# A change to a kernel

A Trainium2 kernel in Tile. Each change is traced through the code before it is run; then its result is given, and at the end why.

## The inputs

From the reference program:

~~~python
D_MODEL = 1024
BATCH = 1
SEQ = 256
DEPTH = 1
HEAD_DIM = 64
N_HEADS_FOX = 8
N_HEADS_MOBA = 8
FOX_WIDTH = N_HEADS_FOX * HEAD_DIM
MOBA_WIDTH = N_HEADS_MOBA * HEAD_DIM
MIX_WIDTH = FOX_WIDTH + MOBA_WIDTH
IN_WIDTH = 3 * FOX_WIDTH + 3 * MOBA_WIDTH + N_HEADS_FOX
Q_BLOCK = 128
MOBA_BLOCK = 256
MOBA_TOPK = 3
MOBA_Q_CHUNK = 64
NUM_BUCKETS = 32
MAX_DISTANCE = 128
N_EXPERTS = 32
TOP_K = 4
D_EXPERT = D_MODEL
SWIGLU_LIMIT = 7.0
SWIGLU_ALPHA = 1.702
EXPERT_ROW_BLOCK = 128
RMS_EPS = 1e-6
D_FF = 2816
F_GROUPS = 4
F_GROUP_CH = 128
F_WIDTH = F_GROUPS * F_GROUP_CH
DA_HEADS = 4
DA_HEAD_DIM = 64
DA_V_DIM = 2 * DA_HEAD_DIM
QK_WIDTH = DA_HEADS * 2 * DA_HEAD_DIM
V_WIDTH = DA_HEADS * DA_V_DIM
GATE_WIDTH = 2 * D_MODEL
IN_WIDTH_2 = F_WIDTH + 2 * QK_WIDTH + V_WIDTH + GATE_WIDTH
REL_BUCKETS = 32
REL_MAX_DIST = 128
NORM_EPS = 1e-6
SUBLN_EPS = 1e-5
_drawn_inputs = setup_inputs
def setup_inputs(seed=0):
    out = dict(first_inputs(seed))
    for name, value in second_inputs(seed + 1).items():
        if name != "x":
            out[name + "_2"] = value
    return out
def setup_inputs(seed=0):
    import zlib
    import numpy as np
    out = dict(_drawn_inputs(seed))
    spreads = {}
    factors = {'g_post_ffn': 3.39,
     'b_router': 2.841,
     'b_gate_up': 8.0,
     'b_down': 8.0,
     'ffn1_norm_2': 6.884,
     'mix_norm_2': 4.402,
     'lambda_q2_2': 37.52,
     'lambda_k2_2': 200.0,
     'subln_g_2': 179.325,
     'ffn2_norm_2': 29.562,
     'final_norm_2': 22.516,
     'rel_bias_2': 7.101,
     'lambda_k1_2': 4.118}
    for name, (base, spread) in spreads.items():
        noise = np.random.default_rng([zlib.crc32(name.encode()), seed]).standard_normal(out[name].shape)
        drawn = base * np.exp(spread * noise) if base else spread * noise
        out[name] = jnp.asarray(drawn.astype(out[name].dtype))
    for name, factor in factors.items():
        out[name] = (out[name] * factor).astype(out[name].dtype)
    return out
~~~

## The kernel

This version passes the check below. Parts that the changes do not touch are left out, as marked.

~~~python
import numpy as np
from contextlib import ExitStack
import concourse.bass as bass
import concourse.tile as tile
from concourse import mybir
import concourse._compat as _compat
def _quiet(msg, *args, **kwargs):
    pass
_compat.warn_once_per_call_stack = _quiet
_compat.log.warn_once_per_call_stack = _quiet
try:
    bass.log.warn_once_per_call_stack = _quiet
# ... lines 13 to 16 left out
BF = mybir.dt.bfloat16
# ... lines 18 to 22 left out
PSUM = bass.MemoryType.PSUM
AX = mybir.AxisListType
T, D, KD = 256, 1024, 8
NE, SL = 32, 64
# ... lines 27 to 39 left out
def _consts():
    p = np.arange(128)
    ident = np.eye(128)
# ... lines 43 to 50 left out
    c1 = np.concatenate([ident, ones, iota, sel3, sel4], axis=1).astype(np.float32)
# ... lines 52 to 78 left out
def build(tc, A, out, dbg=None):
# ... lines 80 to 83 left out
    keep = ctx.enter_context(tc.tile_pool(name="keep", bufs=1))
# ... lines 85 to 101 left out
    ident, ones, iota, sel3 = c1[:, 0:128], c1[:, 128:256], c1[:, 256:384], c1[:, 384:416]
    sel4 = c1[:, 416:424]
    def V(name, j=None):
        a, b = _V[name]
        return vecs[:, a:b] if j is None else vecs[:, a + j:a + j + 1]
# ... lines 107 to 109 left out
    for n, js in (("ada", (0,)), ("win", (0,)), ("ada", (1,)), ("win", (1,)), ("ada", (2, 3)), ("small", ()),
                  ("win", (2, 5)), ("bexp", ()), ("ada", (4,)), ("win", (3,)), ("ada", (5, 6)), ("win", (4,)),
                  ("ada", (7,)), ("wout", (0,)), ("ada", (8, 9)), ("wout", (1,)), ("ada", (10, 11))):
        for j in js:
# ... lines 114 to 118 left out
    for e in range(NE):
        for j in range(4):
            add(("gu", e, j), A["w_gate_up"][e, 256 * j:256 * j + 256, :].rearrange("(k p) f -> p k f", p=128))
        for j in range(2):
            add(("dn", e, j), A["w_down"][e, 512 * j:512 * j + 512, :].rearrange("(k p) f -> p k f", p=128))
    def plan_ffn(n):
        for c in range(11):
            add((n, "gu", c), A[n + "_gu"][c])
            if c % 2 == 0:
                k0 = 2 * c
                nk = min(4, NFF - k0)
                add((n, "dn", c // 2), A[n + "_wd"][128 * k0:128 * (k0 + nk), :].rearrange("(k p) f -> p k f", p=128),
# ... lines 131 to 142 left out
    tiles = {}
# ... lines 144 to 146 left out
    second_e = index["dn", 1, 0]
    def fill():
        while state["issued"] < len(plan):
            i = state["issued"]
            key, src, cols, parts = plan[i]
            if src is None:
# ... lines 153 to 155 left out
            free = [(state["done"].get(c, 0) if c is not None else -1, r, n)
                    for r, rg in enumerate(rings[:1 if i >= first2 else 2 if i >= last_e else 4 if i >= second_e else 5])
                    for n, c in enumerate(rg["slots"]) if c is None or c in state["done"]]
# ... lines 159 to 176 left out
    def chunk(key):
        return tiles[index[key]]
# ... lines 179 to 183 left out
    def split(pool, src, shape, tag, bufs, pattern=None):
        hi = pool.tile(shape, F32R, name=tag + "h", bufs=bufs)
        lo = pool.tile(shape, F32R, name=tag + "l", bufs=bufs)
        nc.scalar.activation(hi, src, AF.Copy)
        nc.vector.tensor_tensor(lo, src, hi.bitcast(F32), op=OP.subtract)
        return hi, lo
    class Stream:
# ... lines 191 to 193 left out
        def _make(self, n, eng=None):
            while self.made < min(n, len(self.pieces)):
# ... lines 196 to 198 left out
                src = view(chunk(key) if key else None)
# ... lines 200 to 206 left out
                nc.scalar.activation(dh, src, AF.Copy)
# ... lines 208 to 216 left out
        def ahead(self, n=None, eng=None):
            self._make(self.used + (self.bufs - 1 if n is None else n), eng)
# ... lines 219 to 247 left out
    pa = fa.enter_context(tc.tile_pool(name="pa", bufs=1, side="right"))
    fs = ExitStack()
    ps = fs.enter_context(tc.tile_pool(name="psa", bufs=2, space=PSUM))
# ... lines 251 to 257 left out
    rest, tri = early[:, 0:1536], early[:, 1536:2048]
    strict = pa.tile([128, 128], F32, name="strict")
    oh = pa.tile([32, 384], F32, name="st", bufs=2)
# ... lines 261 to 277 left out
    for q in range(4):
        for key, cuts in ((("ada", q), (0, 2048, 3072, 4096)), (("win", 0), (1024 * q, 1024 * q + 1024)),
                          (("win", 1), (1024 * q, 1024 * q + 1024))):
            for a, b in zip(cuts, cuts[1:]):
                nc.sync.dma_start(chunk(key)[:, a:b], A[key[0]][key[1]][:, a:b])
# ... lines 283 to 292 left out
    def csb_half(c):
        p = ps.tile([128, 512], F32, name="mm")
        for i in range(4):
            nc.tensor.matmul(p[:, 128 * i:128 * i + 128], lhsT=sg[:, 4 * c + i:4 * c + i + 1].to_broadcast([128, 128]),
                             rhs=ident, start=True, stop=True, skip_group_check=True)
# ... lines 298 to 301 left out
    def ada_cols(j, i, col):
        w = chunk(("ada", j))[:, 2048 + 1024 * i:3072 + 1024 * i]
# ... lines 304 to 308 left out
    def ada_rows(j, r, tag="sc"):
        w = chunk(("ada", j))
# ... lines 311 to 316 left out
        if r == 0:
            ada_row[0] = pa.tile([128, 256], F32, name="row", bufs=1)
            nc.scalar.activation(ada_row[0], p, AF.Copy)
        else:
            nc.vector.tensor_add(ada_row[0], ada_row[0], p)
    def ada_sum(n, dst, b, row=None, tag="sc", bufs=2):
        row = ada_row.pop(0) if row is None else row
# ... lines 324 to 371 left out
    def high(k):
        ht[k] = pa.tile([128, T], F32, name="sq", bufs=3)
        nc.scalar.activation(ht[k], xr[:, k], AF.Identity, bias=mod[:, k:k + 1], scale=gm[:, k:k + 1])
        nc.scalar.activation(hh[:, k], ht[k], AF.Copy)
# ... lines 376 to 399 left out
    def moba_table():
# ... lines 401 to 404 left out
        tb = pa.tile([8, 384], F32, name="st", bufs=2)
        nc.vector.tensor_copy(tb, pb)
        tbd = dram.tile([16, 8, 384], F32, name="tbd")
        nc.sync.dma_start(tbd[:, :, :].rearrange("p h c -> h p c"), tb[:, None, :].to_broadcast([8, 16, 384]))
# ... lines 409 to 413 left out
    def moba_mask(i):
        b = biasM[:, 2 * i:2 * i + 2]
        nc.gpsimd.tensor_tensor(b, b, mask[:, None, :].to_broadcast([128, 2, T]), op=OP.add)
# ... lines 417 to 422 left out
    def proj_tile(st, p, bh, bl, kk=KD, ahead=True):
        for h in range(kk // 4):
            wh, wl = st.get()
# ... lines 426 to 429 left out
            if ahead:
                st.ahead()
    def proj_tok(st, p, bh, bl, between=None):
        for k in range(KD):
            if between:
                between(k)
            wh, wl = st.get()
# ... lines 437 to 439 left out
            st.ahead()
        return p
    bg = keep.tile([128, 3072], BF, name="bg")
    def expert_bias(i):
        b = chunk(("bexp",)) if i < 8 else None
        s, r = zip(*((slice(384 * j, 384 * j + 384), rest[:, 384 * (j % 4):384 * (j % 4) + 384])
                     for j in (i, i - 1, i - 3)))
        if i < 8:
            nc.scalar.activation(bg[0:96, s[0]], b[0:96, s[0]], AF.Copy)
            nc.gpsimd.tensor_tensor(r[0][0:64], b[0:64, s[0]], bg[0:64, s[0]], op=OP.subtract)
        if 1 <= i < 9:
            nc.scalar.activation(bg[0:64, s[1]], r[1][0:64], AF.Copy)
            nc.gpsimd.tensor_tensor(r[1][0:32], r[1][0:32], bg[0:32, s[1]], op=OP.subtract)
        if i >= 3:
            nc.vector.tensor_copy(bg[0:32, s[2]], r[2][0:32])
        if i == 7:
            release(("bexp",))
    def q_tile(n, j):
        p = ps.tile([128, T], F32, name="mm")
        proj_tile(ws, p, hh, hl)
        nc.scalar.activation(qT[n][:, j], p, AF.Copy, scale=0.125)
# ... lines 461 to 465 left out
    for j in range(2):
        nc.vector.tensor_copy(kT["a"][:, 2 * j:2 * j + 2], first[2 + j])
        nc.scalar.activation(qT["a"][:, 2 * j:2 * j + 2], first[j], AF.Copy, scale=0.125)
# ... lines 469 to 474 left out
    az = pa.tile([32, T], F32, name="sq", bufs=3)
# ... lines 476 to 479 left out
    nc.vector.scalar_tensor_tensor(az, z, -1.0, z, op0=OP.mult, op1=OP.max)
    nc.scalar.activation(az, az, AF.Exp, scale=-1.0)
    nc.vector.tensor_scalar(az, az, 1.0, None, op0=OP.add)
    nc.scalar.activation(az, az, AF.Ln)
    nc.vector.scalar_tensor_tensor(z, z, 0.0, az, op0=OP.min, op1=OP.subtract)
    def cum_of(hd):
        cum[hd] = pf8.tile([32, T], F32R, name="cumS", bufs=2)
        nc.scalar.activation(cum[hd], cum["A"], AF.Copy, scale=sel32[0:32, hd:hd + 1])
    def forget_a():
        p = ps.tile([128, 2, 32], F32, name="sc", bufs=2)
        for tt in range(2):
            nc.tensor.transpose(p[:, tt], z[:, 128 * tt:128 * tt + 128], ident[0:32, 0:32])
        nc.vector.tensor_copy(lfT, p)
    def forget_b():
# ... lines 494 to 500 left out
        nc.scalar.activation(hi, pc, AF.Copy)
# ... lines 502 to 507 left out
    def between(k):
        if k == 3:
            forget_a()
        if k == 5:
            forget_b()
        if k:
            expert_bias(k - 1)
    for tt, p in enumerate(proj_tok(ws, [ps.tile([128, 512], F32, name="mm") for _ in range(2)], hh, hl, between)):
# ... lines 516 to 551 left out
    def trans(h):
        s, _ = PT[h]
        pt = ps.tile([128, 384], F32, name="pt", bufs=1)
        for i in range(3):
            nc.tensor.transpose(pt[:, 128 * i:128 * i + 128], s[:, 128 * i:128 * i + 128], ident)
        st_[h] = pa.tile([128, 384], F32, name="st", bufs=2)
        if h % 2 or h > 7:
            nc.scalar.activation(st_[h], pt, AF.Copy)
        else:
            nc.vector.tensor_copy(st_[h], pt)
    def pv(h):
        n, hd = head(h)
        _, sm = PT.pop(h)
        st = st_.pop(h)
# ... lines 566 to 571 left out
        nc.tensor.matmul(pm_[:, 0, o], lhsT=st[:, 0:128], rhs=v[:, 0], start=True, stop=True, skip_group_check=True)
        nc.tensor.matmul(pm_[:, 1, o], lhsT=st[:, 128:256], rhs=v[:, 0], start=True, stop=False,
                         skip_group_check=True)
        nc.tensor.matmul(pm_[:, 1, o], lhsT=st[:, 256:384], rhs=v[:, 1], start=False, stop=True,
# ... lines 576 to 578 left out
    def mixT(j, tag="sc", bufs=2):
        _, mx = pmix.pop(j)
        pt = ps.tile([128, T], F32, name=tag, bufs=bufs)
        for i in range(2):
            nc.tensor.transpose(pt[:, 128 * i:128 * i + 128], mx[:, i], ident)
        nc.scalar.activation(mh[:, j], pt, AF.Copy)
# ... lines 585 to 660 left out
    def along(dst, col, tag="sc", bufs=2, cs=(0, 1)):
        for c in cs:
            p = ps.tile([128, 512], F32, name=tag, bufs=bufs)
            for i in range(4):
                nc.tensor.matmul(p[:, 128 * i:128 * i + 128], lhsT=col[:, 4 * c + i:4 * c + i + 1].to_broadcast(
                    [128, 128]), rhs=ident, start=True, stop=True, skip_group_check=True)
            if dst[0] is None or c and dst[1] is None:
                dst[c] = p
            elif len(dst) == 2:
                nc.scalar.activation(dst[c], p, AF.Copy)
            else:
                for i in range(2):
                    nc.scalar.activation(dst[2 * c + i], p[:, 256 * i:256 * i + 256], AF.Copy)
# ... lines 674 to 683 left out
    for h in range(8, 17):
# ... lines 685 to 711 left out
        if h == 14:
            lgc = pa.tile([128, NE], F32, name="lgc")
            p = ps.tile([128, NE], F32, name="sc", bufs=2)
            for k in range(KD):
                nc.tensor.matmul(p, lhsT=mod[:, 24 + k:25 + k].to_broadcast([128, 128]), rhs=wr[:, k], start=(k == 0),
# ... lines 717 to 741 left out
    def ada_last(r, i):
        w = chunk(("ada", 10 + r))
# ... lines 744 to 773 left out
    def turned(tt, src):
        for c in range(2):
            p = flip[tt, c] = ps.tile([128, 4, 128], F32, name=("mm", "vv")[tt], bufs=2)
            for i in range(4):
                k = 4 * c + i
                nc.tensor.transpose(p[:, i], src[:, tt, 128 * k:128 * k + 128], ident)
    def taken(tt, eng):
        for c in range(2):
            d, p = xT[:, 4 * c:4 * c + 4, 128 * tt:128 * tt + 128], flip.pop((tt, c))
            if eng[c] == "a":
                nc.scalar.activation(d, p, AF.Copy)
# ... lines 785 to 850 left out
    for i in range(2):
        nc.scalar.activation(rows[i], pa_[:, 256 * i:256 * i + 256], AF.Copy)
# ... lines 853 to 872 left out
    nc.vector.tensor_scalar(posm, mk, -BIG, BIG, op0=OP.mult, op1=OP.add)
    h2_rows(0)
    nc.vector.tensor_tensor(posm, posm, pp, op=OP.add)
    S0 = lgk[:, 4:8].rearrange("p (a b) e -> p a (b e)", a=2)
    for tt in range(2):
        nc.vector.tensor_scalar(S0[:, tt], iota[:, 0:SL], posm[:, tt, 0:1], None, op0=OP.is_equal)
    h2_rows(1)
    dump("h2t", h2t)
    nc.vector.tensor_copy(cnt[:, 0:NE], pcnt)
    nc.vector.tensor_reduce(cnt[:, NE:NE + 1], pcnt, axis=AX.X, op=OP.max)
    turned(1, xt)
    taken(1, "aa")
    dump("x1", xT)
    pm = ps.tile([128, 4, 2], F32, name="mix", bufs=1)
    for i in range(4):
        nc.tensor.matmul(pm[:, i], lhsT=rows[i // 2][:, 128 * (i % 2):128 * (i % 2) + 128], rhs=sel4[:, 0:2], start=True,
                         stop=True, skip_group_check=True)
    p = ps.tile([128, 4, 128], F32, name="pt", bufs=1)
    for tt in range(2):
        for k in range(KD):
            nc.tensor.matmul(p[:, k % 4, 64 * (k // 4):64 * (k // 4) + 64], lhsT=h2t[:, tt, 128 * k:128 * k + 128],
                             rhs=S0[:, tt], start=(tt + k == 0), stop=(tt == 1), skip_group_check=True)
    nc.vector.tensor_add(m_, pm, b_)
    nc.vector.tensor_mul(gtf, mod[:, 40:48], V("g_post_ffn"))
    dump("posm", posm)
    fa.close()
    keep2 = ctx.enter_context(tc.tile_pool(name="keep2", bufs=1, side="right", reuse_waits="tile"))
    fm = ExitStack()
    pe = fm.enter_context(tc.tile_pool(name="pe", bufs=1, side="right", reuse_waits="tile"))
    xe = pe.tile([128, 4, 128], F32, name="xe", bufs=2)
    nc.scalar.activation(xe, p, AF.Copy)
    fs.close()
    ps = fm.enter_context(tc.tile_pool(name="pse", bufs=1, space=PSUM, reuse_waits="tile"))
    big = ExitStack()
    pacc = big.enter_context(tc.tile_pool(name="pacc", bufs=1, space=PSUM, side="right", reuse_waits="tile"))
    acc2 = [pacc.tile([128, 2, T], F32, name=f"acc{i}") for i in range(4)]
    acc = [acc2[k // 2][:, k % 2] for k in range(KD)]
    sel = pe.tile([128, NE], BF, name="sel")
    nc.vector.tensor_copy(sel, sel3)
    def slots(e, r, pair=None, S=None):
        z, nb = ("z", 1) if r else ("", 2)
        po = posm[:, :, e]
        if r:
            po = pe.tile([128, 2], F32, name="poz")
            nc.vector.tensor_scalar(po, posm[:, :, e], float(-(32 + SL * r)), None, op0=OP.add)
        made, S = S, pe.tile([128, 2, SL], F32, name="S" + z, bufs=nb) if S is None else S
        if r or e % 2 == 0:
            pair = pe.tile([128, 2, 128], F32, name="Sg" + z, bufs=nb)
        c = slice(0, 128) if r else slice(SL * (e % 2), SL * (e % 2) + SL)
        for tt in range(2):
            if made is None:
                nc.vector.tensor_scalar(S[:, tt], iota[:, 0:SL], po[:, tt:tt + 1], None, op0=OP.is_equal)
            nc.vector.tensor_scalar(pair[:, tt, c], iota[:, c], po[:, tt:tt + 1], gate[:, tt, e:e + 1],
                                    op0=OP.is_equal, op1=OP.mult)
        return S, pair
    def gather(S, pool=None):
        p = ps.tile([128, 512], F32, name="rot", bufs=1)
        for tt in range(2):
            for h in range(2):
                nc.tensor.matmul(p[64 * h:64 * h + 64], lhsT=S[:, tt], rhs=h2t[:, tt, 512 * h:512 * h + 512],
                                 start=(tt == 0), stop=(tt == 1), skip_group_check=True)
        x = pool.tile([128, 512], F32, name="xg") if pool else pe.tile([128, 512], F32, name="glu", bufs=1)
        nc.scalar.activation(x, p, AF.Copy)
# ... lines 936 to 946 stand in the diff
        w = pl8.tile([128, D], F32, name="wz", bufs=1)
        nc.gpsimd.dma_start(w, src)
        return w
    def gate_up(e, xe, pg, pl_, js, r=0):
        lse = sel[0:96, e:e + 1].to_broadcast([96, SL])
        for j in js:
            w = None if r else chunk(("gu", e, j)).rearrange("p (k f) -> p k f", k=2)
            for i, p in enumerate((pg, pl_)):
                if j == 0:
                    for hf in range(2):
                        c = 1024 * i + 512 * hf
                        nc.tensor.matmul(p[64 * hf:64 * hf + 64], lhsT=lse, rhs=bg[0:96, c:c + 512], start=True,
                                         stop=False, skip_group_check=True)
                for kk in range(2):
                    k = 2 * j + kk
                    if r:
                        wk = again(A["w_gate_up"][e, 128 * k:128 * k + 128, 1024 * i:1024 * i + 1024])
                    else:
                        wk = w[:, kk, 1024 * i:1024 * i + 1024]
                    x = xe[:, k % 4, 64 * (k // 4):64 * (k // 4) + 64]
                    for hf in range(2):
                        nc.tensor.matmul(p[64 * hf:64 * hf + 64], lhsT=x, rhs=wk[:, 512 * hf:512 * hf + 512],
                                         start=False, stop=(k == KD - 1), skip_group_check=True)
    def act(pg, pl_, r=0):
        g = pe.tile([128, 512], F32, name="glu", bufs=1)
        nc.vector.tensor_scalar(g, pg, 7.0, None, op0=OP.min)
        s = pe.tile([128, 512], F32, name="sig", bufs=1)
        nc.scalar.activation(s, g, AF.Sigmoid, scale=1.702)
        nc.vector.tensor_mul(s, g, s)
        l = pe.tile([128, 512], F32, name="yz" if r else "lin", bufs=1)
        for c in (slice(0, 256), slice(256, 512)):
            nc.vector.tensor_scalar(l[:, c], pl_[:, c], 7.0, -7.0, op0=OP.min, op1=OP.max)
            nc.vector.scalar_tensor_tensor(l[:, c], l[:, c], 1.0, s[:, c], op0=OP.add, op1=OP.mult)
        return l
    def actT(a, t):
        p = ps.tile([128, 4, 128], F32, name="rot", bufs=1)
        for j in range(4):
            nc.tensor.transpose(p[:, j], a[:, 128 * j:128 * j + 128], ident)
        for j in (0, 2):
            nc.scalar.activation(t[:, j:j + 2], p[:, j:j + 2], AF.Copy)
        return t
    def down_bias(e, py):
        lse = sel[0:96, e:e + 1].to_broadcast([96, SL])
        for oh_ in range(2):
            c = 2048 + 512 * oh_
            nc.tensor.matmul(py[64 * oh_:64 * oh_ + 64], lhsT=lse, rhs=bg[0:96, c:c + 512], start=True, stop=False,
                             skip_group_check=True)
        return py
    def down(e, py, at, r=0):
        for c in range(2):
            w = None if r else chunk(("dn", e, c)).rearrange("p (k f) -> p k f", k=4)
            for j in range(4):
                if r:
                    wk = again(A["w_down"][e, 512 * c + 128 * j:512 * c + 128 * j + 128, :])
                else:
                    wk = w[:, j]
                for oh_ in range(2):
                    nc.tensor.matmul(py[64 * oh_:64 * oh_ + 64], lhsT=at[:, j, 64 * c:64 * c + 64],
                                     rhs=wk[:, 512 * oh_:512 * oh_ + 512], start=False, stop=(c == 1 and j == 3),
                                     skip_group_check=True)
        if r:
            y = pe.tile([128, 512], F32, name="yz", bufs=1)
            nc.scalar.activation(y, py, AF.Copy)
            return y
        o = 64 * (e % 2)
        if e == NE - 1:
            for c in (slice(0, 128), slice(128, 512)):
                nc.vector.tensor_copy(pair["y"][o:o + 64, c], py[0:64, c])
        else:
            nc.scalar.activation(pair["y"][o:o + 64, 0:512], py[0:64], AF.Copy)
        nc.vector.tensor_copy(pair["y"][o:o + 64, 512:1024], py[64:128])
    pair = {}
    def combine2(y, s, ks):
        for k in ks:
            nc.tensor.matmul(acc[k], lhsT=y[:, 128 * k:128 * k + 128], rhs=s, start=False, stop=False,
                             skip_group_check=True)
    def combine(y, s):
        for dd in range(4):
            for oh_ in range(2):
                nc.tensor.matmul(acc[4 * oh_ + dd], lhsT=y[64 * oh_:64 * oh_ + 64, 128 * dd:128 * dd + 128],
                                 rhs=s[64 * oh_:64 * oh_ + 64, :], start=False, stop=False, skip_group_check=True)
    def slots_q(e, n, shape, tag, g=None):
        po = pe.tile([128, 2], F32, name="poz", bufs=1)
        nc.vector.tensor_scalar(po, posm[:, :, e], -64.0, None, op0=OP.add)
        S = pe.tile(shape, F32, name=tag, bufs=1)
        for tt in range(2):
            nc.vector.tensor_scalar(S[:, tt, 0:32 * n].rearrange("p (g s) -> p g s", g=n),
                                    iota[:, None, 0:32].to_broadcast([128, n, 32]), po[:, tt:tt + 1],
                                    None if g is None else gate[:, tt, e:e + 1], op0=OP.is_equal,
                                    **({} if g is None else {"op1": OP.mult}))
        return S
    def gather_q(e, xe, p):
        S = slots_q(e, 1, [128, 2, SL], "Sz")
        for tt in range(2):
# ... lines 1041 to 1047 stand in the diff
        nc.scalar.activation(xe, p[:, 1], AF.Copy)
    def gate_up_q(e, x, p, ks):
        lse = sel[0:96, e:e + 1].to_broadcast([96, 32])
        for k in ks:
            w = chunk(("gu", e, max(k, 0) // 2)).rearrange("p (k f) -> p k f", k=2)
            for g in range(4):
                c = slice(512 * g, 512 * g + 512)
                if k < 0:
                    nc.tensor.matmul(p[32 * g:32 * g + 32], lhsT=lse, rhs=bg[0:96, c], start=True, stop=False,
                                     skip_group_check=True)
                else:
                    nc.tensor.matmul(p[32 * g:32 * g + 32], lhsT=x(k), rhs=w[:, k % 2, c], start=False,
                                     stop=(k == KD - 1), skip_group_check=True)
    def act_q(p, l):
        g = pe.tile([128, 512], F32, name="glu", bufs=1)[0:64]
        nc.vector.tensor_scalar(g, p[0:64], 7.0, None, op0=OP.min)
        s = pe.tile([128, 512], F32, name="sig", bufs=1)[0:64]
        nc.scalar.activation(s, g, AF.Sigmoid, scale=1.702)
# ... lines 1066 to 1119 stand in the diff
        pk = pl8.tile([128, T], I32, name="pk")
        pq = pl8.tile([128, 2], I32, name="pq")
        nc.gpsimd.dma_start(pk, bass.AP(tensor=A["pos"].tensor, offset=A["pos"].offset, ap=[[0, 128], [1, T]]))
        nc.gpsimd.dma_start(pq, A["pos"].rearrange("(a p) -> p a", p=128))
        bscr["b"] = bucket = pl8.tile([128, 2, T], BF, name="bucket")
        def hl(t, shape, nm):
            parts = []
            for i, (op, by) in enumerate(((OP.arith_shift_right, 12), (OP.bitwise_and, 4095))):
                ti = pl8.tile([128, 512], I32, name="aTz")[:, 0:shape[1]]
                nc.vector.tensor_scalar(ti, t, by, None, op0=op)
                if nm == "pk":
                    tf = pe.tile([128, 512], F32, name=("sig", "lin")[i], bufs=1)[:, 0:T]
                else:
                    tf = pl8.tile(shape, F32, name=nm + str(i))
                nc.vector.tensor_copy(tf, ti)
                parts.append(tf)
            hi, lo = parts
            return hi, lo
        kh, kl = hl(pk, [128, T], "pk")
        qh, ql = hl(pq, [128, 2], "pq")
        rel = pe.tile([128, 2, T], F32, name="glu", bufs=1)
        for a in range(2):
            r1 = pl8.tile([128, 512], F32, name="aTz")[:, 0:T]
            nc.vector.tensor_scalar(r1, kh, qh[:, a:a + 1], 4096.0, op0=OP.subtract, op1=OP.mult)
            nc.vector.tensor_scalar(rel[:, a], kl, ql[:, a:a + 1], None, op0=OP.subtract)
            nc.vector.tensor_add(rel[:, a], rel[:, a], r1)
        n = pl8.tile([128, 2, T], F32, name="nrel")
        nc.vector.scalar_tensor_tensor(n, rel, -1.0, rel, op0=OP.mult, op1=OP.max)
        nc.vector.tensor_scalar(bucket, rel, 0.0, 16.0, op0=OP.is_gt, op1=OP.mult)
        bscr["n"] = n
    def bucket_step(i):
        for th in BID_THR[3 * i:3 * i + 3]:
            nc.vector.scalar_tensor_tensor(bscr["b"], bscr["n"], float(th), bscr["b"], op0=OP.is_ge, op1=OP.add)
    def bias_step(b):
        m = pl8.tile([128, 2, T], U8, name="bm", bufs=1)
        nc.vector.tensor_scalar(m, bscr["b"], float(b), None, op0=OP.is_equal)
        for h in range(4):
            t0 = _V["rel_bias_2"][0] + 4 * b + h
            val = vecs[:, t0:t0 + 1]
            if b == 0:
                nc.vector.tensor_copy(bias2[:, h], val[:, :, None].to_broadcast([128, 2, T]))
            else:
                nc.vector.copy_predicated(bias2[:, h], m, val[:, :, None].to_broadcast([128, 2, T]))
    steps = [lambda i=i: bucket_step(i) for i in range(5)] + [lambda b=b: bias_step(b) for b in range(32)]
    def by_half(p):
        return p[0::2] + p[1::2]
    def ffn_pieces(n):
        gu_, dn_ = [], []
        for t in range(NFF):
            gu_.append([((n, "gu", t // 2), lambda c, t=t, i=i, h=h: c.rearrange("p (k n) -> p k n", k=KD)[
                :, 4 * h:4 * h + 4, 256 * i + 128 * (t % 2):256 * i + 128 * (t % 2) + 128],
                t % 2 == 1 and i == 1 and h == 1) for i in range(2) for h in range(2)])
            dn_.append([((n, "dn", t // 4), lambda c, t=t, h=h: c[:, 1024 * (t % 4) + 512 * h:
                                                                 1024 * (t % 4) + 512 * h + 512],
                         h == 1 and (t % 4 == 3 or t == NFF - 1)) for h in range(2)])
        out_ = by_half(gu_[0] + gu_[1])
        for t in range(2, NFF):
            out_ += gu_[t] + dn_[t - 2]
        a, b = dn_[NFF - 2:]
        return out_ + [a[0], b[0], a[1], b[1]]
    pieces = ffn_pieces("ffn1") + by_half(cols(("win2", 1))) + cols(("win2", 2)) + krows(("win2", 3), KD) \
        + krows(("win2", 0), KD)
    for j in (4, 5, 6, 7):
        pieces += cols(("win2", j))
    for j in range(KD):
        pieces += [cols(("wf",), 4, KD)[j], cols(("wa",), 4, KD)[j]]
    pieces += by_half(cols(("wout2", 0))) + cols(("wout2", 1)) + ffn_pieces("ffn2")
    def gates():
        for tt in range(2):
            nc.scalar.activation(gate[:, tt], lg[:, tt], AF.Exp, bias=nm2[:, tt:tt + 1])
            nc.vector.scalar_tensor_tensor(gate[:, tt], gate[:, tt], 1.0, mk[:, tt], op0=OP.mult, op1=OP.mult,
                                           accum_out=gs[:, tt:tt + 1])
        nc.vector.reciprocal(gs, gs)
        for tt in range(2):
            nc.vector.tensor_scalar(gate[:, tt], gate[:, tt], gs[:, tt:tt + 1], None, op0=OP.mult)
        dump("gate", gate)
    gates()
    S, Sg = slots(0, 0, None, S0)
    for i in range(4):
        nc.vector.memset(acc2[i], 0.0)
    def rounds():
        full = [ET.PE, ET.Activation, ET.DVE, ET.Pool]
        why = "a count of at most 256 tokens"
        v = nc.values_load(cnt[0:1, NE:NE + 1], engines=full, min_val=0, max_val=T,
                           skip_runtime_bounds_check_because=why)
        with tc.If(v > 32 + SL):
            for e in range(NE):
                v = nc.values_load(cnt[0:1, e:e + 1], engines=full, min_val=0, max_val=T,
                                   skip_runtime_bounds_check_because=why)
                with ExitStack() as st:
                    for r in range(1, 4):
                        st.enter_context(tc.If(v > 32 + SL * r))
                        S, Sz = slots(e, r)
                        x = gatherT(gather(S), None, r)
                        pg, pl_, py = (ps.tile([128, 512], F32, name="h", bufs=3) for _ in range(3))
                        gate_up(e, x, pg, pl_, range(4), r)
                        az = actT(act(pg, pl_, r),
                                  pl8.tile([128, 512], F32, name="aTz")[:, :].rearrange("p (a b) -> p a b", a=4))
                        down_bias(e, py)
                        combine(down(e, py, az, r), sgT(Sz, r))
    pend = None
    fw = ExitStack()
    for e in range(NE):
        if e == 2:
            close_ring()
            pl8 = fm.enter_context(tc.tile_pool(name="pl8", bufs=1, side="right", reuse_waits="tile"))
            buckets()
        if e == NE - 1:
            close_ring()
            close_ring()
            pws = fw.enter_context(tc.tile_pool(name="pws", bufs=1, reuse_waits="tile"))
            ws = Stream(pws, pieces, 8)
        nxt = slots(e + 1, 0, Sg) if e + 1 < NE else None
        v = nc.values_load(cnt[0:1, e:e + 1], engines=[ET.PE, ET.Activation, ET.DVE], min_val=0, max_val=T,
# ... lines 1234 to 1239 stand in the diff
        if e % 2 == 0:
            pair["y"] = pl8.tile([128, D], F32, name="wz", bufs=1) if e % 4 else pe.tile([128, D], F32, name="y", bufs=1)
            nc.gpsimd.memset(pair["y"], 0.0)
        else:
            turned_ = sgT(Sg, 0, pl8 if e % 4 == 3 else None)
        def few(k):
            return xe[:, k % 4, 64 * (k // 4):64 * (k // 4) + 32]
        def further(k):
            return xq[:, 128 * (k % 2) + 32 * (k // 2):128 * (k % 2) + 32 * (k // 2) + 32]
        for js in ((0,), (1,), (2,)) if e < 3 else ((0, 1, 2),):
            ks = range(2 * js[0] - (js[0] == 0), 2 * js[-1] + 2)
            with tc.If(v > 32) as many:
                gate_up(e, xe, pg, pl_, js)
                with tc.If(v > SL):
# ... lines 1254 to 1259 stand in the diff
                release(("gu", e, j))
        x = gather(nxt[0], pl8 if e > 2 else None) if nxt else None
        if e < 3:
            gatherT(x, xn)
        def between():
            if e > 2 and nxt:
# ... lines 1266 to 1290 stand in the diff
        release(("gu", e, 3))
        for j in range(2):
            release(("dn", e, j))
        if nxt:
            Sg = nxt[1]
# ... lines 1296 to 1302 stand in the diff
    sums = []
    for k in range(KD):
        nc.tensor.matmul(acc[k], lhsT=pend[0][:, 128 * k:128 * k + 128], rhs=pend[1], start=False, stop=True,
                         skip_group_check=True)
        if k % 2:
            sq = pe.tile([128, 512], F32, name=("sig", "xe", "xe", "glu")[k // 2], bufs=1 + (1 < k < 6))[
                :, :].rearrange("p (i t) -> p i t", i=2)
            nc.scalar.activation(sq, acc2[k // 2], AF.Square)
            if 1 < k < KD - 1:
                nc.vector.tensor_add(sq, sq, sums)
            if k < KD - 1:
                sums = sq
    for n, q in enumerate((sums, sq)):
        for i in range(2):
            nc.tensor.matmul(pss, lhsT=ones, rhs=q[:, i], start=(n + i == 0), stop=(n + i == 2),
                             skip_group_check=True)
    ws.ahead(1)
    ws.ahead(2, nc.gpsimd)
    rs_y = keep.tile([128, KD, T], F32, name="bias8")[:, 0]
    v = pe.tile([128, 512], F32, name="lin", bufs=1)[:, 0:T]
    nc.vector.tensor_scalar(v, pss, 1.0 / D, 1e-6, op0=OP.mult, op1=OP.add)
    nc.scalar.activation(rs_y, v, AF.Ln)
    nc.scalar.activation(rs_y, rs_y, AF.Exp, scale=-0.5)
    ws.ahead(4, nc.gpsimd)
    dump("bias2", bias2)
    fm.close()
    fb = ExitStack()
    pb2 = fb.enter_context(tc.tile_pool(name="pb2", bufs=1, side="right", reuse_waits="tile"))
    pg = fb.enter_context(tc.tile_pool(name="pg", bufs=1, space=PSUM, reuse_waits="tile"))
    def begin(xh, xl, g, make_x, add, third):
        p = []
        pss = pg.tile([128, 2, T], F32, name="ss", bufs=1)
        if not add:
            for _ in range(5):
                nc.tensor.matmul(pss[:, 1], lhsT=ones, rhs=c1[:, 0:T], start=True, stop=True, skip_group_check=True)
        pss = pss[:, 0]
        w = []
        sums = []
        def products(k):
            if k == 0:
                p[:] = [pg.tile([128, 2, T], F32, name="gu", bufs=3) for _ in range(2)]
            if k % 4 == 0:
                w[:] = [ws.get() for _ in range(4)]
            s = slice(128 * (k % 4), 128 * (k % 4) + 128)
            for i, (a, x) in enumerate(((0, xh), (1, xh), (0, xl))):
                for t in range(4):
                    nc.tensor.matmul(p[t // 2][:, t % 2], lhsT=w[t][a][:, s], rhs=x[:, k],
                                     start=(k == 0 and i == 0 and t % 2 == 0), stop=(k == KD - 1 and i == 2),
                                     skip_group_check=True)
        def high(k):
            nc.scalar.activation(xh[:, k], xT[:, k], AF.Copy, scale=V(g, k))
        def low(*ks):
            for k in ks:
                nc.vector.scalar_tensor_tensor(xl[:, k], xT[:, k], V(g, k), xh[:, k].bitcast(F32), op0=OP.mult,
                                               op1=OP.subtract)
        def square(k):
            sq = third() if k == 4 else pb2.tile([128, 2, T], F32, name="sq", bufs=2)
            nc.scalar.activation(sq, xT[:, k:k + 2], AF.Square)
            if add and k:
                nc.gpsimd.tensor_add(sq, sq, sums.pop())
            sums.append(sq)
        def sum_of(sq, start, stop):
            for i in range(2):
# ... lines 1366 to 1414 left out
    def ffn(n, g, make_x, add):
# ... lines 1416 to 1427 left out
        def gu(t):
            p = pg.tile([128, 2, T], F32, name="gu", bufs=3)
# ... lines 1430 to 1432 left out
        def evac(t, p):
            a = pf_.tile([128, 2, T], F32, name="a", bufs=2)
            nc.vector.tensor_tensor(a, p, r[:, None, :].to_broadcast([128, 2, T]), op=OP.mult)
# ... lines 1436 to 1439 left out
        def dn(ts):
# ... lines 1441 to 1454 left out
        for t in range(2, NFF):
            gu(t)
            dn([t - 2])
        dn([NFF - 2, NFF - 1])
        fx.close()
        return pd
    def mixer(make_x):
# ... lines 1462 to 1469 left out
        dft = keep.tile([128, 1536], F32, name="bg")
# ... lines 1471 to 1473 left out
        held = [rings[1]["pool"].tile([128, 4096], F32, name=f"ring{i}") for i in range(2)]
# ... lines 1475 to 1479 left out
        def pt(evac):
            p = pg.tile([128, 2, T], F32, name="gu", bufs=3)[:, 0]
            proj_tile(ws, p, xh, xl)
            evac(p)
        def ptok(dst):
            p = [pg.tile([128, 512], F32, name="gu", bufs=3) for _ in range(2)]
            for tt, p in enumerate(proj_tok(ws, p, xh, xl)):
                nc.scalar.activation(dst[:, tt], p, AF.Copy, scale=rt[:, tt:tt + 1])
# ... lines 1488 to 1510 left out
        def pa(h):
            p = ps_.tile([128, 2, T], F32, name="at", bufs=1)
            for qt in range(2):
                a = att.pop((h, qt))
                for kt in range(2):
                    nc.tensor.transpose(p[:, kt, 128 * qt:128 * qt + 128], a[:, 128 * kt:128 * kt + 128], ident)
            at_[h] = pmx.tile([128, 2, T], F32, name="atT", bufs=2)
            nc.scalar.activation(at_[h], p, AF.Copy)
        def pb(h):
            at = at_.pop(h)
            po = ps_.tile([128, T], F32, name="ot", bufs=1)
            for kt in range(2):
                nc.tensor.matmul(po, lhsT=v2[:, kt, 128 * h:128 * h + 128], rhs=at[:, kt], start=(kt == 0),
# ... lines 1524 to 1529 left out
        def pc(h):
            o, sq = o_.pop(h)
            po = pg.tile([128, T], F32, name="ss", bufs=1)
# ... lines 1533 to 1535 left out
            nc.scalar.activation(oh[:, h], o, AF.Copy)
# ... lines 1537 to 1539 left out
        def fa(g):
            c = dft
            p = ps_.tile([128, 2, T], F32, name="at", bufs=1)
# ... lines 1543 to 1548 left out
            nc.scalar.activation(at_[g], p, AF.Copy)
        def fb(g):
# ... lines 1551 to 1555 left out
            nc.scalar.activation(yh[:, g], po, AF.Copy)
# ... lines 1557 to 1581 left out
        prt = ps_.tile([128, 2, T], F32, name="at", bufs=1)
        for tt in range(2):
            nc.tensor.transpose(prt[:, tt, 0:128], r[:, 128 * tt:128 * tt + 128], ident)
# ... lines 1585 to 1606 left out
        def split_merged(nt):
            m = ms[nt]
            nc.scalar.activation(gh[:, nt], m[:, 0], AF.Copy)
            nc.gpsimd.tensor_tensor(gl[:, nt], m[:, 0], gh[:, nt].bitcast(F32), op=OP.subtract)
        for nt in range(KD):
            p = pg.tile([128, 2, T], F32, name="gu", bufs=3)
# ... lines 1613 to 1624 left out
    def post_moe(k):
# ... lines 1626 to 1628 left out
        nc.vector.scalar_tensor_tensor(t, acc[k], gtf[:, k:k + 1], rs_y, op0=OP.mult, op1=OP.mult)
# ... lines 1630 to 1633 left out
    def out_proj(k):
# ... lines 1635 to 1640 left out
        if k == 0:
            pp = [pg.tile([128, 2, T], F32, name="gu", bufs=3) for _ in range(2)]
# ... lines 1643 to 1655 left out
        elif 1 < k < 6:
            po[k + 2] = pg.tile([128, 2, T], F32, name="gu", bufs=3)[:, 0]
# ... lines 1658 to 1665 left out
    for k in range(KD):
# ... lines 1667 to 1670 left out
        if k % 2:
            sq = xsq[:, k - 1:k + 1]
            nc.scalar.activation(sq, xT[:, k - 1:k + 1], AF.Square)
            if k < KD - 2:
                nc.scalar.activation(xg[:, k], xT[:, k], AF.Copy, scale=g)
            sums.append(sq)
    pss = pg.tile([128, T], F32, name="ss", bufs=1)
# ... lines 1678 to 1682 left out
    for c in range(4):
        x = xg[:, 2 * c:2 * c + 2]
        if c < 3:
            nc.vector.tensor_tensor(x, x, rs[:, None, :].to_broadcast([128, 2, T]), op=OP.mult)
# ... lines 1687 to 1762 left out
~~~

## The check

Each version is built for the chip and then run in the instruction-level simulator with its race detector on. The run must end, and the outputs must be finite and agree with the reference within bounds. A version can fail by a data race, a semaphore race, a deadlock, NaN or inf, wrong values, a read of memory that it has not written, or a refusal by the build. The simulator fills memory that was never written with NaN and refuses most reads of bytes that still belong to an earlier tile. Tile gives a tile its slot at its first write; tiles of one tag take their slots in the order in which the code first writes them, while other ready work may be reordered; a deadlock over slots is found when the kernel is built. The race detector takes semaphore waits and drains, with what follows from them, as order. Queue order serves between TensorE's matmuls and transposes, except in the row-tile case below; on another engine it does not order a compute instruction's write after an earlier compute instruction's read, whatever the distance. It also counts as data races, when nothing orders them, two engines on one PSUM bank and 32-partition quadrant, reads included; two matmuls from different row tiles of one tiling mode into one bank and quadrant; and two Pool instructions in which different Q7 cores both read or both write the same 16 partitions, the cores being counted from each operand's start partition. A wait on an engine's compute instruction covers its earlier compute instructions. Most reads of SBUF or PSUM bytes last written under another tensor's name are refused, padding included.

## Change 1, to the kernel above

~~~diff
--- before.py
+++ after.py
@@ -936,11 +936,12 @@
         return x
     def gatherT(x, t, r=0):
         return actT(x, pl8.tile([128, 4, 128], F32, name="xez") if r else t)
-    def sgT(Sg, r=0, pool=None):
+    def sgT(Sg, r=0, pool=None, s=None):
         p = ps.tile([128, T], F32, name="rot", bufs=1)
         for tt in range(2):
             nc.tensor.transpose(p[:, 128 * tt:128 * tt + 128], Sg[:, tt], ident)
-        s = (pool or pe).tile([128, T], F32, name="SgT" + ("z" if r else ""), bufs=1)
+        if s is None:
+            s = (pool or pe).tile([128, T], F32, name="SgT" + ("z" if r else ""), bufs=1)
         nc.scalar.activation(s, p, AF.Copy)
         return s
     def again(src):
@@ -1041,7 +1042,7 @@
             for g in range(4):
                 nc.tensor.matmul(p[32 * g:32 * g + 32, 0], lhsT=S[:, tt, 0:32], rhs=h2t[:, tt, T * g:T * g + T],
                                  start=(tt == 0), stop=(tt == 1), skip_group_check=True)
-        x = pe.tile([128, T], F32, name="SgTz", bufs=1)
+        x = pe.tile([128, 512], F32, name="yz", bufs=1)[:, 0:T]
         nc.scalar.activation(x, p[:, 0], AF.Copy)
         for c in range(2):
             nc.tensor.transpose(p[:, 1, 128 * c:128 * c + 128], x[:, 128 * c:128 * c + 128], ident)
@@ -1066,54 +1067,39 @@
         nc.vector.tensor_scalar(l, p[64:128], 7.0, -7.0, op0=OP.min, op1=OP.max)
         nc.vector.scalar_tensor_tensor(l, l, 1.0, g, op0=OP.add, op1=OP.mult)
         nc.vector.tensor_mul(l, l, s)
-    def down_s(e, at, py):
-        lse = sel[0:96, e:e + 1].to_broadcast([96, 32])
-        for g in range(4):
-            nc.tensor.matmul(py[32 * g:32 * g + 32, 0:T], lhsT=lse, rhs=bg[0:96, 2048 + T * g:2048 + T * g + T],
-                             start=True, stop=False, skip_group_check=True)
-        l = yield
+    def turn_q(l, at):
         p = ps.tile([128, 4, 64], F32, name="rot", bufs=1)
         for j in range(4):
             nc.tensor.transpose(p[:, j], l[:, 128 * j:128 * j + 128], ident[0:64, 0:64])
         nc.scalar.activation(at[:, :, 0:64], p, AF.Copy)
+    def bias_q(e, p):
+        lse = sel[0:96, e:e + 1].to_broadcast([96, 32])
+        for g in range(4):
+            nc.tensor.matmul(p[32 * g:32 * g + 32, 0:T], lhsT=lse, rhs=bg[0:96, 2048 + T * g:2048 + T * g + T],
+                             start=True, stop=False, skip_group_check=True)
+    def down_q(e, at, p):
         for c in range(2):
             w = chunk(("dn", e, c)).rearrange("p (k f) -> p k f", k=4)
             for j in range(4):
                 for g in range(4):
-                    nc.tensor.matmul(py[32 * g:32 * g + 32, 0:T], lhsT=at[:, j, 32 * c:32 * c + 32],
+                    nc.tensor.matmul(p[32 * g:32 * g + 32, 0:T], lhsT=at[:, j, 32 * c:32 * c + 32],
                                      rhs=w[:, j, T * g:T * g + T], start=False, stop=(c == 1 and j == 3),
                                      skip_group_check=True)
+    def rows_q(e, p):
         o = 64 * (e % 2)
         for g in range(4):
-            d, q = pair["y"][o:o + 32, T * g:T * g + T], py[32 * g:32 * g + 32, 0:T]
+            d, q = pair["y"][o:o + 32, T * g:T * g + T], p[32 * g:32 * g + 32, 0:T]
             if g % 2:
                 nc.vector.tensor_copy(d, q)
             else:
                 nc.scalar.activation(d, q, AF.Copy)
-        yield
-    def down_q(e, l):
-        p = ps.tile([128, 4, 64], F32, name="rot", bufs=1)
-        for j in range(4):
-            nc.tensor.transpose(p[:, j], l[:, 128 * j:128 * j + 128], ident[0:64, 0:64])
-        at = pe.tile([128, 4, 64], F32, name="aTq")
-        nc.scalar.activation(at, p, AF.Copy)
-        st = sgT(slots_q(e, 4, [128, 2, 128], "Sgz", 1), 1)
-        p = ps.tile([128, 512], F32, name="rot", bufs=1)
-        lse = sel[0:96, e:e + 1].to_broadcast([96, 32])
-        for o in range(2):
-            nc.tensor.matmul(p[64 * o:64 * o + 32], lhsT=lse, rhs=bg[0:96, 2048 + 512 * o:2560 + 512 * o], start=True,
-                             stop=False, skip_group_check=True)
-        for j in range(4):
-            for o in range(2):
-                for c in range(2):
-                    w = chunk(("dn", e, c)).rearrange("p (k f) -> p k f", k=4)
-                    g = 64 * o + 32 * c
-                    nc.tensor.matmul(p[g:g + 32], lhsT=at[:, j, 32 * c:32 * c + 32],
-                                     rhs=w[:, j, 512 * o:512 * o + 512], start=(c == 1 and j == 0), stop=(j == 3),
-                                     skip_group_check=True)
+    def combine_q(p, s):
         y = pe.tile([128, 512], F32, name="yz", bufs=1)
-        nc.scalar.activation(y, p, AF.Copy)
-        return y, st
+        nc.scalar.activation(y[:, 0:T], p[:, 0:T], AF.Copy)
+        for i in range(2):
+            for g in range(4):
+                nc.tensor.matmul(acc[2 * g + i], lhsT=y[32 * g:32 * g + 32, 128 * i:128 * i + 128],
+                                 rhs=s[32 * g:32 * g + 32, :], start=False, stop=False, skip_group_check=True)
     bias2 = keep2.tile([128, 4, 2, T], F32, name="bias2")
     bscr = {}
     def buckets():
@@ -1234,6 +1220,8 @@
                            skip_runtime_bounds_check_because="a count of at most 256 tokens")
         xq = pe.tile([128, T], F32, name="xq")
         lq = pe.tile([64, 512], F32, name="lq")
+        az = pe.tile([128, 4, 64], F32, name="aTq")
+        sz = pe.tile([128, T], F32, name="SgTz", bufs=1)
         at = pe.tile([128, 4, 128], F32, name="aT", bufs=1)
         xn = pe.tile([128, 4, 128], F32, name="xe", bufs=2) if nxt else None
         pl_, pg, pq = (ps.tile([128, 512], F32, name="h", bufs=3) for _ in range(3))
@@ -1254,6 +1242,8 @@
                     if js[0] == 0:
                         gather_q(e, xq, ps.tile([128, 2, T], F32, name="rot", bufs=1))
                     gate_up_q(e, further, pq, ks)
+                    if js[-1] == 2:
+                        sgT(slots_q(e, 4, [128, 2, 128], "Sgz", 1), 1, None, sz)
             with many.Else():
                 gate_up_q(e, few, pg, ks)
             for j in js:
@@ -1266,25 +1256,36 @@
                 gatherT(x, xn)
             if pend is not None:
                 combine2(*pend, range(4) if e % 2 == 0 else range(4, 8))
-        with tc.If(v > 32) as many:
+        def main(further_=None):
             gate_up(e, xe, pg, pl_, (3,))
             a = act(pg, pl_)
+            if further_:
+                further_()
             between()
             down_bias(e, pl_)
             actT(a, at)
             down(e, pl_, at)
-            with tc.If(v > SL):
-                gate_up_q(e, further, pq, range(6, 8))
-                act_q(pq, lq)
-                combine(*down_q(e, lq))
-        with many.Else():
-            gate_up_q(e, few, pg, range(6, 8))
-            l = pe.tile([128, 512], F32, name="lin", bufs=1)[0:64]
-            act_q(pg, l)
-            between()
-            d = down_s(e, at, pl_)
-            next(d)
-            d.send(l)
+        def rest():
+            gate_up_q(e, further, pq, range(6, 8))
+            act_q(pq, lq)
+        with tc.If(v > SL) as most:
+            main(rest)
+            turn_q(lq, az)
+            bias_q(e, pq)
+            down_q(e, az, pq)
+            combine_q(pq, sz)
+        with most.Else():
+            with tc.If(v > 32) as many:
+                main()
+            with many.Else():
+                gate_up_q(e, few, pg, range(6, 8))
+                l = pe.tile([128, 512], F32, name="lin", bufs=1)[0:64]
+                act_q(pg, l)
+                between()
+                bias_q(e, pl_)
+                turn_q(l, at)
+                down_q(e, at, pl_)
+                rows_q(e, pl_)
         if e % 2:
             pend = pair["y"], turned_
         xe = xn
@@ -1296,7 +1297,7 @@
         for _ in range(2):
             if steps and e >= 2:
                 steps.pop(0)()
-        if e == 21:
+        if e == 25:
             rounds()
     nc.scalar.preload_act_table_set(LNEXP)
     pss = ps.tile([128, T], F32, name="rot", bufs=1)
~~~

### Trace

Step 1. The diff, hunk by hunk.
- `sgT` gains `s=None`, so the destination may be a tile declared elsewhere. Its PSUM is tag `rot`.
- `gather_q` stages `x` in tag `yz` ([128,512], first T columns) instead of `SgTz`.
- `down_s` is split into `turn_q`, `bias_q`, `down_q` and `rows_q`. The old `down_q` goes, and `combine_q` adds `y` into `acc` with 32-row operands.
- Per expert, `az` (tag `aTq`, [128,4,64]) and `sz` (tag `SgTz`, [128,T]) are declared beside `xq` and `lq`.
- The early `If(v > SL)` fills `sz` when `js[-1] == 2`.
- The tail becomes `If(v > SL)`, else `If(v > 32)`, else few. `main` and `rest` are Python functions.
- `rounds()` moves from e = 21 to e = 25.

Step 2. `s=None` in `sgT`. Existing callers are `sgT(Sg, 0, pl8 …)` and `sgT(Sz, r)`, which still take `(pool or pe).tile`. The new call passes `1, None, sz`, so r=1 is unused and `s` is `sz`. `s is None` is false for a tile, and the whole [128,T] of `sz` is written from a fully written `p`. Closed.

Step 3. `gather_q` on tag `yz`, one slot. Does another `yz` tile live across it? `x` is written by one activation and read by the two transposes at the end of `gather_q`. The next `yz` in the expert is `y` in `combine_q`, and in `rounds` there are `l` in `act` and `y` in `down`, with `actT` reading `l` before `y` is written. The first writes follow code order and each earlier tile has had its last reader. The slice 0:T is the only part read. No slot cycle.

Step 4. `SgTz` as `sz`: it now lives from the early block to `combine_q`. Is any `SgTz` first-written between? `gather_q` left that tag, and `turned_` uses `SgT`. `rounds` uses `SgTz` after expert 25 has ended. The tag holds one live tile at a time. `Sgz` and `poz` in `slots_q` are short: `Sz` from `gather_q` keeps its own tag, and `poz` is read before the second `slots_q` rewrites it.

Step 5. Is `sz` written on every path that reads it? The write is under `If(v > 32)` then `If(v > SL)`, with `js[-1] == 2`. For e < 3 the trips are (0,), (1,), (2,), so the third writes. For e ≥ 3 the single trip (0,1,2) has `js[-1]` equal to 2. The read is under `If(v > SL)` on the same `v`. `az` is written by `turn_q` in the block that reads it, all of 0:64. `xq` is `gather_q`'s output under the same condition.

Step 6. `rot` has one slot. Order for 3 ≤ e < 31 with v > 64: for odd e the p of the `sgT` that makes `turned_`, then `gather_q`'s p, `sgT`'s p, `gather`'s p, then `gatherT`, `actT`, `turn_q`. Each is drained by a scalar activation before the next first write, in code order. `rest` takes no `rot`. PSUM remains 4 acc banks, 3 `h` and 1 `rot`.

Step 7. `main(rest)`. `act` uses `glu`, `sig`, `lin`; then `act_q(pq, lq)` wants `glu` and `sig`. The last readers of `act`'s `g` and `s` (`tensor_mul`, then `scalar_tensor_tensor`) precede, and `a` is `lin`, which `act_q` does not touch. `lq` is separate from `a`. `down_bias(e, pl_)` overwrites `pl_` after `act` read it. For k = 6, 7 `gate_up_q` reads `("gu", e, 3)`, released only after the whole tail.

Step 8. `bias_q(e, pq)`. Are earlier sums still needed? `act_q` has read both `p[0:64]` and `p[64:128]`. Four matmuls with `start=True` go to quadrants g = 0..3, one per quadrant, columns 0:256. The Trainium skill's PSUM page says the clear is per bank and written quadrant, so g=1 does not disturb g=0. `down_q` then adds 8 terms per quadrant, `start=False`. The old start trick at `c == 1` is gone with the old layout.

Step 9. Indices. `l` row 32c+s, column 128j+f is hidden channel 512c+128j+f. `turn_q` puts it at `at[f, j, 32c+s]`, and `w[:, j]` of chunk `("dn", e, c)` holds those rows. Output `p[32g+s, 0:256]` is model columns 256g to 256g+255. In `combine_q`, `acc[2*g + i]` covers columns 256g+128i, and `y[…,128*i:…]` matches: g=0 gives acc 0,1; g=3 gives acc 6,7. `slots_q(e, 4, …, 1)` repeats 32 slots four times, so row 32g+s of `sz` holds the gate for slot 64+s. Right for every g. `rounds` begins at 96, so no row is counted twice.

Step 10. Row tiles in `combine_q`. Operands start at 0, 32, 64, 96 on both sides, equal as the TensorE page asks; that page measures row tiles at 96. Do two row tiles meet in one bank? `acc[2g+i]` is `acc2[g][:, i]`, so row tile g writes only bank g. Against the `combine2` in `between`: `combine_q` waits on the activation writing `y`, which waits on `down_q`, later on TensorE than `combine2`. Hence ordered. For the next expert with 2 < e < 31, gate_up and the `gather` copies read PSUM written later than `combine_q`, and `gatherT`'s transposes wait on such a copy before `combine2`. Ordered too. In `rounds`, `combine` uses 64-row tiles, another tiling mode, after waiting for its own `y`. Whether the builder accepts an operand at 96 without an explicit tile position is not shown; the skill permits it.

Step 11. Branches. `between()` is now traced in three exclusive branches instead of two; each writes `xn` and reads `x` and `pend` unaltered. `at` is written in one branch at run time. The few path runs `bias_q`, `turn_q`, `down_q`, `rows_q` in place of the two generator steps, with `pl_` first written by `bias_q` and `pair["y"]` already memset. `v` is loaded on PE, Activation and DVE, and the moved instructions use only those.

Step 12. Names. `def rest()` rebinds `rest`, which `expert_bias` closes over. Its printed calls run in the projection phase. No printed later reader exists. `az` inside `rounds` is its own local.

Step 13. `rounds` at e = 25. `again` takes the single `wz` slot in `pl8`. At e = 21 the pending `y` was from e = 20; now it is from e = 24, where `e % 4` is 0, so it is in `pe`. `turned_` at 25 has `25 % 4 == 1`, thus `pe`, tag `SgT`. The last `wz` holder, from e = 22, was consumed by `combine2` at 24 and 25. A call at 23 would have met a pending `wz`; 25 does not. The final close of rings in the expert loop is at 31.

Step 14. Weighing. No fault was found. Tags and sizes in `pe` are the same as before, so space does not grow. The riskiest access is the 32-row accumulation into `acc`; `acc[2 * g + i]` with `acc2[k // 2]` closes it, keeping each row tile in its own bank, and the wait through `y` orders it after `combine2`. The remaining doubt is a builder rule on partition 96 or on the nested Else. The forecast is a pass.

Verdict before the run: it passes the check (chance of passing: 80 in 100).

### Result

The version passed the check. It also gave the right result on a Trainium2 chip.

## Why change 1 passed

A near version deadlocked:

~~~text
DeadlockException: Deadlock detected!
Tile wz_13932 (needed by I-13896, BassTileConditionalBlock from kernel.py::1191) is waiting for a slot of tag 'wz' (without tag= or offset=, a tile's tag is its name) of pool 'pl8' (bufs=1); all of that tag's slots are held by wz_13089.
Tile ring2_29776 (needed by I-29777, InstDMACopy from kernel.py::174) is waiting for a slot of tag 'ring2' (without tag= or offset=, a tile's tag is its name) of pool 'ring0' (bufs=1); all of that tag's slots are held by ring2_13474.
If the tiles on a line above must be live at the same time, raise bufs= for their tag or give some of them another tag.
  line 1759, in kernel: with tile.TileContext(nc) as tc:
~~~

From that version to this one:

~~~diff
--- before.py
+++ after.py
@@ -1298,5 +1298,5 @@
             if steps and e >= 2:
                 steps.pop(0)()
-        if e == 27:
+        if e == 25:
             rounds()
     nc.scalar.preload_act_table_set(LNEXP)
~~~

The run passes because `rounds()` is called when no pending operand sits in `wz`. That tag has one slot in `pl8`, shared by `again`, which loads weights with `w = pl8.tile([128, D], F32, name="wz", bufs=1)`, and by `pair["y"]` when an even e has `e % 4` nonzero. A pair's `y` stays live after its odd expert: `pend = pair["y"], turned_` is read by `combine2` in the next two experts.

With `if e == 25:` the pending `y` is expert 24's. 24 % 4 is 0, so it lives in `pe` under tag `y`. The previous `wz` holder, from expert 22, was last read by `between()` in experts 24 and 25, both traced before `rounds()`. The slot can be handed over.

With `if e == 27:` the pending `y` is expert 26's, and 26 % 4 is 2, so it holds `wz` until the `combine2` of experts 28 and 29. The conditional block of `rounds()`, which comes before them, needs a new `wz`. The message shows this: `wz_13932`, needed by a BassTileConditionalBlock, waits while `wz_13089` holds the only slot. The message does not say whose tile `wz_13089` is, but the code leaves one candidate: outside `rounds()` only `pair["y"]` takes the tag, and expert 26's is the last before the call. The `ring2` wait is likely a consequence: the weight stream stalls behind the same block.

The deciding rule, one slot per `bufs=1` tag, comes from the code and the message.

The trace in hindsight. The forecast was right. Step 13 decided it: it puts the pending `y` at 25 in `pe`, has expert 22's `wz` consumed at 24 and 25, and says a call at 23 would meet a pending `wz`; 27 fails by the same arithmetic. One clause is false: step 10 has `gate_up` read PSUM, but its matmuls only write it; the activation in `gather` is the read that `gatherT` waits on, so the ordering still holds. The eight `down_q` terms per quadrant, the eight PSUM banks, the offsets 64 and 96 and `acc2[g][:, i]` recount correctly. Step 14 ranked the 32-row accumulation as riskier than the moved call. Its doubts, an operand at partition 96 and the nested Else, are settled: the build accepted both and the chip result was right.

To carry over. When a call that takes a `bufs=1` tag moves to another loop trip, work out for that trip which earlier tile of the tag is still awaiting a reader traced after the call; here whether the pair's even expert has `e % 4` equal to 0 or 2 decides between a pass and a deadlock at build.
